# A change to a kernel

A Trainium2 kernel in raw Bass. Each change is traced through the code before it is run; then its result is given, and at the end why.

## The inputs

From the reference program:

~~~python
D_MODEL = 1024
BATCH = 1
SEQ = 256
DEPTH = 2
MEM_LEN = 256
N_EVEN = (DEPTH + 1) // 2
N_ODD = DEPTH // 2
D_FF = 2816
NORM_EPS = 1e-6
ATTN_BLOCK = 128
RET_HEADS = 4
RET_DK = 128
RET_DV = 128
RET_CHUNK = 128
RET_ROPE_BASE = 10000.0
SSM_HEADS = 8
SSM_HEAD_DIM = 64
SSM_D_INNER = SSM_HEADS * SSM_HEAD_DIM
SSM_D_STATE = 64
SSM_GROUPS = 2
SSM_CONV = 4
SSM_CHUNK = 128
SSM_CONV_DIM = SSM_D_INNER + 2 * SSM_GROUPS * SSM_D_STATE
EVEN_SPLITS = (RET_HEADS * RET_DK, RET_HEADS * RET_DK, RET_HEADS * RET_DV, RET_HEADS * RET_DV, SSM_D_INNER, SSM_CONV_DIM, SSM_HEADS)
EVEN_IN = sum(EVEN_SPLITS)
EVEN_MIX = RET_HEADS * RET_DV + SSM_D_INNER
NSA_HEADS = 8
NSA_KV_HEADS = 2
NSA_HEAD_DIM = 64
NSA_CMP_BLOCK = 32
NSA_CMP_STRIDE = 16
NSA_CMP_HIDDEN = 256
NSA_SEL_BLOCK = 64
NSA_TOPN = 16
NSA_WINDOW = 512
NSA_SEL_QBLOCK = 64
NSA_FORCE_SCORE = 1e6
SWA_HEADS = 8
SWA_KV_HEADS = 2
SWA_HEAD_DIM = 64
SWA_WINDOW = 128
ODD_IN = sum(ODD_SPLITS)
XATTN_HEADS = 4
~~~

The reference program's inputs, by name, type and shape:

~~~text
x: float32 [1, 256, 1024]
mem: float32 [1, 256, 1024]
norm_w: float32 [2, 4, 1024]
final_norm_w: float32 [1024]
mem_norm_w: float32 [1024]
ffn_w_gate: float32 [2, 2, 1024, 2816]
ffn_w_up: float32 [2, 2, 1024, 2816]
ffn_w_down: float32 [2, 2, 2816, 1024]
xattn_wq: float32 [2, 1024, 1024]
xattn_wkv: float32 [2, 1024, 2048]
xattn_wo: float32 [2, 1024, 1024]
even_w_in: float32 [1, 1024, 3336]
even_w_out: float32 [1, 1024, 1024]
ssm_conv_w: float32 [1, 4, 768]
ssm_conv_b: float32 [1, 768]
ssm_dt_bias: float32 [1, 8]
ssm_a_log: float32 [1, 8]
ssm_d: float32 [1, 8]
ssm_norm_w: float32 [1, 512]
odd_w_in: float32 [1, 1024, 2072]
odd_w_out: float32 [1, 1024, 1024]
nsa_cmp_pe: float32 [1, 2, 32, 64]
nsa_cmp_w1: float32 [1, 2, 2048, 256]
nsa_cmp_w2: float32 [1, 2, 256, 64]
swa_sinks: float32 [1, 8]
~~~

## The kernel

This version passes the check below. Parts that the changes do not touch are left out, as marked.

~~~python
from contextlib import ExitStack
import numpy as np
import concourse.bass as bass
from concourse import mybir
F32 = mybir.dt.float32
F32R = mybir.dt.float32r
BF16 = mybir.dt.bfloat16
ALU = mybir.AluOpType
ACT = mybir.ActivationFunctionType
AX = mybir.AxisListType
P = 128
SEQ, MEM, D = 256, 256, 1024
TT = SEQ // P
KT = D // P
DFF = 2816
CW = 256
FJ = DFF // CW
CHUNK = KT * CW
EPS = 1e-6
RING = 3
BIG = 1e30
RET_H, DK = 4, 128
# ... lines 23 to 26 left out
HD, NH = 64, 8
N_CMP, CMP_STRIDE, CMP_BLK = 15, 16, 32
# ... lines 29 to 57 left out
    scale = DK ** -0.5
# ... lines 59 to 78 left out
FFN_CHUNKS = 3 * FJ
# ... lines 80 to 88 left out
    for layer in range(2):
# ... lines 90 to 112 left out
def build(nc, d, out):
    at, n_chunks = chunk_plan()
    ctx = ExitStack()
    with ctx:
        def sb(name, shape, dt=F32):
            return ctx.enter_context(nc.sbuf_tensor(name, shape, dt))
        def sem(name):
            return ctx.enter_context(nc.semaphore(name))
        ps = ctx.enter_context(nc.psum_tensor("ps", [P, 8, 512], F32))
        x = sb("x", [P, TT, D])
        xn = sb("xn", [P, TT, D])
        hT = sb("hT", [P, KT, 2, SEQ], F32R)
        hT_hi, hT_lo = hT[:, :, 0, :], hT[:, :, 1, :]
        memT_hi = sb("memT_hi", [P, KT, MEM], F32R)
        memT_lo = sb("memT_lo", [P, KT, MEM], F32R)
        raw = sb("raw", [P, RING, CHUNK])
        w_hi = sb("w_hi", [P, RING, CHUNK], F32R)
        w_lo = sb("w_lo", [P, RING, CHUNK], F32R)
        xk = sb("xk", [P, KT, MEM])
        xv = sb("xv", [P, TT, D])
        norm_w = sb("norm_w_rows", [P, D])
        consts = sb("consts", [P, CONST_W])
        masks_f = xk[:, 0:3, :].rearrange("p a b -> p (a b)")
        masks = sb("masks", [P, MASK_W], BF16)
        msum = sb("msum", [P, 4])
# ... lines 138 to 143 stand in the diff
        small_w_lo = sb("small_w_lo", [P, SMALL_W], F32R)
        conv_w = sb("conv_w", [P, CONV_W, XT])
        conv_b = sb("conv_b", [P, XT])
        head_rows = sb("head_rows", [P, 4, SSM_H])
# ... lines 148 to 154 left out
        def part(at_, shape):
            size = int(np.prod(shape))
            assert at_ + size <= ARENA, (at_, shape)
            v = arena[:, at_:at_ + size]
            if len(shape) == 1:
                return v
            names = "abcde"[:len(shape)]
            sizes = {k: s for k, s in zip(names[1:], shape[1:])}
            return v.rearrange(f"p ({' '.join(names)}) -> p {' '.join(names)}", **sizes)
# ... lines 164 to 174 left out
        ident = const("ident")
        mem_rows = xv[:, :, :]
        raw_in = [sem(f"raw_in{i}") for i in range(RING)]
        hi_done = sem("hi_done")
        lo_done = sem("lo_done")
        chunks_used = sem("chunks_used")
        small_in = sem("small_in")
        x_in = [sem(f"x_in{t}") for t in range(TT)]
        ident_in = sem("ident_in")
        mem_in = sem("mem_in")
        norm_w_in = sem("norm_w_in")
        out_sent = sem("out_sent")
        consts_made = sem("consts_made")
        small_w_set = sem("small_w_set")
        row_done = sem("row_done")
        smalls_split = sem("smalls_split")
        neg_half_set = sem("neg_half_set")
        sq_done = sem("sq_done")
        rstd_done = sem("rstd_done")
        xn_done = sem("xn_done")
        transposed = sem("transposed")
# ... lines 196 to 202 stand in the diff
        gu_hi_done = sem("gu_hi_done")
        gu_done = sem("gu_done")
        oT_hi_done = sem("oT_hi_done")
        oT_done = sem("oT_done")
        kv_read = sem("kv_read")
        act_step, dve_step, pool_step = sem("act_step"), sem("dve_step"), sem("pool_step")
# ... lines 209 to 218 stand in the diff
            kind = name[0]
            if kind == "even":
                s = name[1]
                col = {"q": 0, "k": 512, "v": 1024, "g": 1536, "z": 2048, "x": 2560}[s[0]] + CW * int(s[1])
# ... lines 223 to 245 left out
        def landed(n):
            return 16 * sum(pieces[m] for m in range(n % RING, n + 1, RING))
        def parts_of(n):
            slot = n % RING
            if n in named and named[n][0] == "odd" and named[n][1][0] == "q":
                src = raw[:, slot, :].rearrange("p (k g i c) -> p k g i c", g=2, i=2, c=HD)
                hi, lo = (w[:, slot, :].rearrange("p (k i g c) -> p k i g c", g=2, i=2, c=HD) for w in (w_hi, w_lo))
                return [(hi[:, :, i, :, :], lo[:, :, i, :, :], src[:, :, :, i, :]) for i in range(2)]
            return [(w_hi[:, slot, :], w_lo[:, slot, :], raw[:, slot, :])]
        def slot_k(n, width):
            return raw[:, n % RING, :].rearrange("p (k c) -> p k c", c=width)
        g_act = part(0, [512])
# ... lines 258 to 263 stand in the diff
            xpad = part(0, [XT, SEQ + 3])
            ld = xk[:, :, :].rearrange("p k c -> p (k c)").rearrange("p (t h s) -> p t h s", t=TT, h=SSM_H)
# ... lines 266 to 364 left out
        def small_loads():
            rows = [d["ssm_dt_bias"][0], d["ssm_a_log"][0], d["ssm_d"][0], d["swa_sinks"][0]]
            w_in = {"dt": d["even_w_in"][0][:, EVEN_IN - SSM_H:EVEN_IN], "gate": d["odd_w_in"][0][:, 1280:1304]}
            loads = [(consts[:, P:], d["consts"][:, P:]), (masks_f, d["masks"]),
                     (small_w[:, DT_AT:GATE_AT].rearrange("p (k c) -> p k c", k=KT), w_view(w_in["dt"])),
                     (small_w[:, GATE_AT:GATE_AT + KT * 3 * NH].rearrange("p (k c) -> p k c", k=KT),
                      w_view(w_in["gate"])),
                     (w2[:, 0, :, :], d["nsa_cmp_w2"][0, 0].rearrange("(t p) c -> p t c", p=P)),
                     (w2[:, 1, :, :], d["nsa_cmp_w2"][0, 1].rearrange("(t p) c -> p t c", p=P)),
                     (ssm_nw[:, :], d["ssm_norm_w"][0].partition_broadcast(P))]
            loads += [(head_rows[:, i, :], r.partition_broadcast(P)) for i, r in enumerate(rows)]
            return loads
        def strided_loads():
            loads = [(conv_b[:, :], d["ssm_conv_b"][0].rearrange("(t p) -> p t", p=P))]
            loads += [(conv_w[:, w, :], d["ssm_conv_w"][0, w].rearrange("(t p) -> p t", p=P))
                      for w in range(CONV_W)]
            loads += [(pe_pairs[:, kv, :], d["nsa_cmp_pe"][0, kv].rearrange("(i r) c -> (r c) i", r=2))
                      for kv in range(2)]
            return loads
        SMALL = 16 * (len(small_loads()) + len(strided_loads()))
        @block.sync
        def _(sp):
            def load(n, dst_view, src):
                if n >= RING:
                    sp.wait_ge(lo_done, n - RING + 1)
                sp.dma_start(dst_view, src).then_inc(raw_in[n % RING], 16)
            def named_chunks(first, last):
                for n in range(first, last):
                    if n >= RING:
                        sp.wait_ge(lo_done, n - RING + 1)
                    for (kind, arg), src in pieces_of(named[n]):
                        dst = slot_k(n, arg) if kind == "k" else slot_k(n, CW)[:, :, arg:arg + P]
                        sp.dma_start(dst, src).then_inc(raw_in[n % RING], 16)
            def ffn(layer, which, first=False):
                base = at["ffn", layer, which]
# ... lines 400 to 423 stand in the diff
            for t in range(TT):
                sp.dma_start(x[:, t, :], d["x"][0, t * P:(t + 1) * P, :]).then_inc(x_in[t], 16)
            ffn(0, 0, first=True)
            named_chunks(at["ffn", 0, 0] + FFN_CHUNKS, at["ffn", 0, 1])
            ffn(0, 1)
            named_chunks(at["ffn", 0, 1] + FFN_CHUNKS, at["ffn", 1, 0])
            ffn(1, 0)
            named_chunks(at["ffn", 1, 0] + FFN_CHUNKS, at["ffn", 1, 1])
# ... lines 432 to 438 stand in the diff
        @block.scalar
        def _(act):
            made, steps = [0], [0]
            def step(ins):
                steps[0] += 1
                ins.then_inc(act_step, 1)
                act.wait_ge(act_step, steps[0])
            def hi_upto(limit):
                for n in range(made[0], min(limit, n_chunks)):
                    act.wait_ge(raw_in[n % RING], landed(n))
                    if n >= RING:
                        act.wait_ge(chunks_used, n - RING + 1)
                    for hi, _, src in parts_of(n):
                        ins = nc.scalar.activation(hi, src, ACT.Copy)
                    ins.then_inc(hi_done, 1)
                    made[0] = n + 1
            def squares(v, src, ready, ahead=0, tiles=(0, 1)):
                for t in tiles:
                    if t:
                        hi_upto(ahead)
                    for h in range(2):
                        ready(t, h)
                        squared = ps[:, 2 * t + h, :] if v != 1 else mem_squares[:, t, h, :]
                        nc.scalar.activation(squared, src[:, t, h * 512:(h + 1) * 512], ACT.Square,
                                             scale=D ** -0.5, accum_out=msum[:, 2 * t + h:2 * t + h + 1])\
                          .then_inc(sq_done, 1)
            def evac_hi(w, dst, tiles=(0, 1)):
                for t in tiles:
# ... lines 467 to 474 stand in the diff
                    if v == 0:
# ... lines 476 to 487 stand in the diff
            def kv_chunk(layer, i):
                act.wait_ge(chunks_used, at["kv", layer, i] + 1)
                pv = ps[:, KV_BANK[layer][i], :].rearrange("p (a c) -> p a c", a=2)
                dst = xk[:, 2 * i:2 * i + 2, :] if i < 4 else xv[:, :, (i - 4) * CW:(i - 3) * CW]
                nc.scalar.activation(dst, pv, ACT.Copy).then_inc(kv_read, 1)
                hi_upto(at["kv", layer, i] + 4)
            def ffn(layer, which):
                f, base = 2 * layer + which, at["ffn", layer, which]
                def gate_out(j, used):
                    act.wait_ge(chunks_used, used)
                    if not isinstance(j, int) or j + f:
# ... lines 499 to 505 stand in the diff
                def up_out(j, used):
                    act.wait_ge(chunks_used, used)
                    if not isinstance(j, int) or j + f:
                        act.wait_ge(up_read, j + f * FJ)
                    nc.scalar.activation(up_lo, ps[:, 2:4, SEQ:], ACT.Copy).then_inc(up_copied, 1)
                def hidden(count, dst):
                    act.wait_ge(mult_done, count)
                    nc.scalar.activation(dst, gu.rearrange("p (k c) -> p k c", k=2),
                                         ACT.Copy).then_inc(gu_hi_done, 1)
                def turn(j, between=lambda c: None):
                    def split(m):
                        act.wait_ge(raw_in[m % RING], (j - 1) * 16 + landed(m))
                        act.wait_ge(chunks_used, (j - 1) * 3 + (m - RING + 1))
                        nc.scalar.activation(w_hi[:, m % RING, :], raw[:, m % RING, :], ACT.Copy).then_inc(hi_done, 1)
                    gate_out(j, j * 3 + base)
                    split(base + 2 + RING)
                    silu(j)
                    between(0)
                    up_out(j, j * 3 + (base + 1))
                    split(base + 3 + RING)
                    between(1)
                    act.wait_ge(chunks_used, j * 3 + (base + 2))
                    hidden(j + (f * FJ + 1), gu_hi)
                    split(base + 4 + RING)
# ... lines 530 to 545 stand in the diff
                silu(FJ - 1)
                up_out(FJ - 1, base + FFN_CHUNKS - 2)
                hidden((f + 1) * FJ, gu_hi_last)
# ... lines 549 to 551 left out
            def cross(layer):
                u = 4 * layer
                wq, wo = at["wq", layer, 0], at["wo", layer, 0]
                def queries_read(i):
                    act.wait_ge(chunks_used, wq + i + 1)
                    nc.scalar.activation(cr.q[:, 2 * i:2 * i + 2, :],
                                         ps[:, i % 3, :].rearrange("p (a c) -> p a c", a=2),
                                         ACT.Copy, scale=XD ** -0.5).then_inc(xs_["q_read"], 1)
# ... lines 560 to 805 left out
        def _(dve):
            made, steps, r = [0], [0], [0]
            V = nc.vector
            def step(ins):
                steps[0] += 1
                ins.then_inc(dve_step, 1)
                dve.wait_ge(dve_step, steps[0])
            def lo_upto(limit):
                for n in range(made[0], min(limit, n_chunks)):
                    dve.wait_ge(hi_done, n + 1)
                    for hi, lo, src in parts_of(n):
                        ins = V.tensor_tensor(lo, src, hi.bitcast(F32), ALU.subtract)
                    ins.then_inc(lo_done, 1)
# ... lines 819 to 855 stand in the diff
                    for h in range(2):
                        if t == 0 or h == 0:
                            dve.wait_ge(row_done, 3 * (r[0] - 1) + 2 * t + h + 1)
# ... lines 859 to 873 stand in the diff
                def product(j):
                    dve.wait_ge(silu_done, j + (f * FJ + 1))
                    dve.wait_ge(up_read, j + (f * FJ + 1))
                    if not isinstance(j, int) or j + f:
                        dve.wait_ge(gu_done, j + f * FJ)
                    V.tensor_tensor(gu, g_act, up.rearrange("p m c -> p (m c)"), ALU.mult).then_inc(mult_done, 1)
                def hidden_lo(j, hi, lo):
                    dve.wait_ge(gu_hi_done, j + (f * FJ + 1))
                    V.tensor_tensor(lo, gu.rearrange("p (k c) -> p k c", k=2), hi.bitcast(F32),
                                    ALU.subtract).then_inc(gu_done, 1)
                def turn(j, between=lambda c: None):
                    def split(m):
                        dve.wait_ge(hi_done, (j - 1) * 3 + (m + 1))
                        V.tensor_tensor(w_lo[:, m % RING, :], raw[:, m % RING, :],
                                        w_hi[:, m % RING, :].bitcast(F32), ALU.subtract).then_inc(lo_done, 1)
                    gate_sum(j)
                    split(base + 2 + RING)
                    between(0)
                    up_sum(j)
                    product(j)
                    split(base + 3 + RING)
                    between(1)
                    hidden_lo(j, gu_hi, gu_lo)
                    split(base + 4 + RING)
                    between(2)
                lo_upto(base + 3)
                gate_sum(0)
                lo_upto(base + 4)
                up_sum(0)
                product(0)
# ... lines 904 to 913 stand in the diff
                up_sum(FJ - 1)
                product(FJ - 1)
# ... lines 916 to 922 stand in the diff
                def maxima(h):
                    dve.wait_ge(xs_["s_mm"], u + h + 1)
                    V.tensor_reduce(cr.nmax[:, 2 * h:2 * h + 2], ps[:, 4 + h, :].rearrange("p (t c) -> p t c", t=2),
                                    axis=AX.X, op=ALU.max, negate=True).then_inc(xs_["nmax"], 1)
                def probabilities(h):
                    dve.wait_ge(xs_["p_exp"], 2 * (u + h + 1))
                    step(V.reciprocal(cr.fac[:, 2 * h:2 * h + 2], cr.rs[:, 2 * h:2 * h + 2]))
                    V.tensor_tensor(cr.p[:, h, :, :], cr.p[:, h, :, :],
                                    cr.fac[:, 2 * h:2 * h + 2].unsqueeze(2).to_broadcast([P, 2, MEM]),
                                    ALU.mult).then_inc(xs_["p_done"], 1)
# ... lines 933 to 936 left out
                    probabilities(h - 1)
                probabilities(XH - 1)
# ... lines 939 to 945 stand in the diff
                if i:
                    dve.wait_ge(es["rot_done"], i)
                pair = ps[:, e % 3, :].rearrange("p (t h i two) -> p t h i two", t=TT, h=2, two=2)
                cosr, sinr = const("cos", TT, 64), const("sin", TT, 64)
                for t in range(TT):
                    c, s = (v[:, t, :].unsqueeze(1).to_broadcast([P, 2, 64]) for v in (cosr, sinr))
                    for r, (which, table) in enumerate(((0, c), (1, s), (0, s), (1, c))):
                        ins = V.tensor_tensor(ev.rot[r][:, t, :, :],
                                              pair[:, t, :, :, which], table, ALU.mult)
                ins.then_inc(es["rot_read"], 1)
# ... lines 956 to 1155 left out
            def compress_in():
                dve.wait_ge(os_["pick_mm"], 1)
                for kv in range(2):
                    pairs = ps[:, 4, kv * 256:(kv + 1) * 256].rearrange("p (g n i) -> p g n i", g=2, i=8)
                    for half in range(2):
                        for g in range(2):
                            ins = V.tensor_tensor(
# ... lines 1163 to 1166 left out
                ins.then_inc(os_["xc_done"], 1)
                dve.wait_ge(os_["xc_hi_done"], 1)
                V.tensor_tensor(od.xc_lo, od.xc.rearrange("p k i g n -> p (k i g n)"), od.xc_hi.bitcast(F32),
                                ALU.subtract).then_inc(os_["xc_lo_done"], 1)
            def mem_rows_done(c):
                if c < 2:
                    norm_rows(1, tiles=(c,))
                else:
# ... lines 1175 to 1181 stand in the diff
            even()
# ... lines 1183 to 1191 stand in the diff
            odd()
# ... lines 1193 to 1199 stand in the diff
        def _(pool):
            G = nc.gpsimd
            steps = [0]
            def step(ins):
                steps[0] += 1
# ... lines 1205 to 1214 stand in the diff
                return G.tensor_tensor(dst, tmp, neg_half[:, 0:width], ALU.pow)
            def norm(v):
                for t in range(TT):
                    pool.wait_ge(sq_done, 4 * v + 2 * t + 2)
                    step(G.tensor_scalar(msq[:, t:t + 1], msum[:, 2 * t:2 * t + 1], msum[:, 2 * t + 1:2 * t + 2], EPS,
# ... lines 1220 to 1227 stand in the diff
                for i in range(4):
                    pool.wait_ge(es["rot_read"], i + 1)
                    a, b, c, e = ev.rot
                    dst = ev.q_rot if i < 2 else ev.k_rot
                    for t in range(TT):
# ... lines 1233 to 1235 left out
                        ins = G.tensor_tensor(dst[:, t, hs, 1, :], r[2], r[3], ALU.add)
                    ins.then_inc(es["rot_done"], 1)
# ... lines 1238 to 1246 left out
                G.tensor_tensor(ev.xh[:, 1], ev.xh[:, 1],
                                head_rows[:, 2, :].unsqueeze(2).to_broadcast([P, SSM_H, HP]),
                                ALU.mult).then_inc(es["dx_done"], 1)
# ... lines 1250 to 1253 left out
            def seg_weights(t):
                pool.wait_ge(es["conv_done"], 3)
                pool.wait_ge(es["dta_done"], 1)
# ... lines 1257 to 1263 stand in the diff
            norm(0)
            norm(1)
            pool.wait_ge(small_in, SMALL)
            norm(2)
            even()
            for v in range(3, 10):
                norm(v)
                if v == norm_no(1, 1):
                    pool.wait_ge(hT_done, 4 * SETS["norm", 1, 1] + 4)
                    G.memset(od.kcT, 0.0)
                    G.memset(od.xc_hi_wide[:, 960:].bitcast(F32), 0.0)
                    G.memset(od.xc_lo_wide[:, 960:].bitcast(F32), 0.0).then_inc(os_["zeros_set"], 1)
        @block.tensor
        def _(pe):
            mm = nc.tensor.matmul
# ... lines 1279 to 1282 left out
            def cols(w, n, k, width, lo, hi):
                return w[:, n % RING, k * width + lo:k * width + hi]
            def to_features(n, dst, a_hi, a_lo, tiles=(0, 1), col0=0):
                for m in tiles:
                    lo, hi = col0 + m * P, col0 + (m + 1) * P
                    for k in range(KT):
                        last = product3(dst[:, m * SEQ:(m + 1) * SEQ],
# ... lines 1290 to 1302 stand in the diff
                for t in tiles:
                    ts = slice(t * P, (t + 1) * P)
                    for k in range(KT):
# ... lines 1306 to 1309 left out
            def down(n, a_hi, a_lo, first, final, last_bank=None):
                for t in range(TT):
                    ts = slice(t * P, (t + 1) * P)
                    for h in range(2):
                        if last_bank and t and h:
                            last_bank()
                        for k in range(2):
                            last = product3(ps[:, 4 + 2 * t + h, :], a_hi[:, k, ts], a_lo[:, k, ts],
                                            cols(w_hi, n, k, D, h * 512, (h + 1) * 512),
                                            cols(w_lo, n, k, D, h * 512, (h + 1) * 512),
                                            first and k == 0, final and k == 1)
                        if final and 2 * t + h < 3:
                            last.then_inc(row_done, 1)
# ... lines 1323 to 1355 stand in the diff
                    last = product3(ps[:, 3, 0:SEQ], small_w_hi[:, c0:c0 + P], small_w_lo[:, c0:c0 + P],
                                    hT_hi[:, k, :], hT_lo[:, k, :], k == 0, k == KT - 1)
# ... lines 1358 to 1364 left out
            def ffn(layer, which):
                f, base = 2 * layer + which, at["ffn", layer, which]
# ... lines 1367 to 1384 stand in the diff
                    hidden_down(j + f * FJ, n + 2, first, False)
                turn(1, True)
                with pe.Fori(2, FJ) as j:
# ... lines 1388 to 1727 left out
            def values(r):
# ... lines 1729 to 1737 left out
                for h in range(4):
                    out_ps = ps[64 * (h % 2):64 * (h % 2) + 64, bank, (h // 2) * SEQ:(h // 2 + 1) * SEQ]
                    first = True
                    for w in units:
# ... lines 1742 to 1747 left out
                        first = False
                    if a == 1:
# ... lines 1750 to 1755 stand in the diff
            pe.wait_ge(smalls_split, 1)
            even()
# ... lines 1758 to 1787 left out
~~~

## The check

Each version is built for the chip and then run in the instruction-level simulator with its race detector on. The run must end, and the outputs must be finite and agree with the reference within bounds. A version can fail by a data race, a semaphore race, a deadlock, NaN or inf, wrong values, a read of memory that it has not written, or a refusal by the build. The simulator fills memory that was never written with NaN and refuses most reads of bytes that still belong to an earlier tile.

## Change 1, to the kernel above

~~~diff
--- before.py
+++ after.py
@@ -138,6 +138,8 @@
         msq = sb("msq", [P, 16])
         rstd = sb("rstd", [P, 2])
         neg_half = sb("neg_half", [P, 8])
+        half_rstd = sb("half_rstd", [P, 2])
+        norm_cols = sb("norm_cols", [P, 2 * 4 * KT])
         DT_AT, GATE_AT, SMALL_W = 0, KT * SSM_H, KT * SSM_H + KT * 3 * NH + 120
         small_w = xk[:, :, :].rearrange("p k c -> p (k c)")[:, 1024:1024 + SMALL_W]
         small_w_hi = sb("small_w_hi", [P, SMALL_W], F32R)
@@ -196,7 +198,11 @@
         hT_hi_done = sem("hT_hi_done")
         hT_done = sem("hT_done")
         x_added = sem("x_added")
-        gate_copied, gate_read = sem("gate_copied"), sem("gate_read")
+        gate_copied, gate_read, gate_scaled = sem("gate_copied"), sem("gate_read"), sem("gate_scaled")
+        norm_flat_in, norm_cols_mm, norm_cols_done = sem("norm_flat_in"), sem("norm_cols_mm"), sem("norm_cols_done")
+        first_half_done, cols_hi_done, half_done = sem("first_half_done"), sem("cols_hi_done"), sem("half_done")
+        first_in = sem("first_in")
+        row_mm, row_read = sem("row_mm"), sem("row_read")
         up_copied, up_read = sem("up_copied"), sem("up_read")
         silu_done = sem("silu_done")
         mult_done = sem("mult_done")
@@ -209,10 +215,16 @@
         SETS = {("norm", 0, 0): 0, "mem": 1, ("norm", 0, 1): 2, "mix0": 3, ("norm", 0, 2): 4,
                 ("norm", 0, 3): 5, ("norm", 1, 0): 6, ("norm", 1, 1): 7, ("norm", 1, 2): 8,
                 ("norm", 1, 3): 9}
-        def row_bank(w, t, kh):
-            return 2 * t + kh
         def norm_no(layer, i):
             return 1 + 4 * layer + i if layer or i else 0
+        ROWS = {v: i for i, v in enumerate((1, 2, 3, 6, 7, 9))}
+        HI_SETS = {w: i for i, w in enumerate((SETS["mem"], SETS["norm", 0, 1], SETS["mix0"], SETS["norm", 0, 2],
+                                               SETS["norm", 1, 1], SETS["norm", 1, 2]))}
+        def block_order(w):
+            return [(0, 0), (1, 0), (0, 1), (1, 1)] if w == 0 else [(0, 0), (0, 1), (1, 0), (1, 1)]
+        def norm_col(v, k):
+            c = (v - 1 if v else 0) * KT + k
+            return norm_cols[:, c:c + 1]
         def w_view(ap):
             return ap.rearrange("(k p) c -> p k c", p=P)
         def pieces_of(name):
@@ -258,6 +270,8 @@
         gu = part(512, [512])
         gate_lo, gate, up_lo, up = (part(1024 + 512 * i, [2, SEQ]) for i in range(4))
         mem_squares = part(3072, [TT, 2, 512])
+        rstd_row = part(6144, [SEQ])
+        norm_flat = part(6400, [P])[0:2 * 4 * KT, :]
         gu_hi, gu_lo, gu_hi_last, gu_lo_last = (
             arena_r[:, i * 512:(i + 1) * 512].rearrange("p (k c) -> p k c", k=2) for i in range(4))
         class Even:
@@ -400,24 +414,37 @@
                 gate, up = (d[w][layer, which].rearrange("(k p) (j c) -> j p k c", p=P, c=CW)
                             for w in ("ffn_w_gate", "ffn_w_up"))
                 down = d["ffn_w_down"][layer, which].rearrange("(j k p) c -> j p k c", k=2, p=P)
-                load(base, slot_k(base, CW), gate[0])
+                if first:
+                    for kh in range(2):
+                        ks = slice(4 * kh, 4 * kh + 4)
+                        sp.dma_start(slot_k(base, CW)[:, ks, :], gate[0][:, ks, :])\
+                          .then_inc(raw_in[0] if kh else first_in, 16)
+                else:
+                    load(base, slot_k(base, CW), gate[0])
                 load(base + 1, slot_k(base + 1, CW), up[0])
                 def turn(j):
                     for c, (w, width, row) in enumerate(((gate, CW, j + 1), (up, CW, j + 1), (down, D, j))):
                         n = base + 2 + c
-                        if not (first and isinstance(j, int) and c == 0):
+                        if not (first and isinstance(j, int) and j == 0 and c == 0):
                             sp.wait_ge(lo_done, j * 3 + (n - RING + 1))
-                        sp.dma_start(slot_k(n, width), w[bass.ds(row, 1)].rearrange("a p k c -> (a p) k c"))\
+                        sp.dma_start(slot_k(n, width),
+                                     w[bass.ds(row, 1)].rearrange("a p k c -> (a p) k c"))\
                           .then_inc(raw_in[n % RING], 16)
                 if first:
                     turn(0)
+                    turn(1)
                     sp.dma_start(mem_rows, d["mem"][0].rearrange("(t p) c -> p t c", p=P)).then_inc(mem_in, 16)
-                    for dst, src in small_loads():
-                        sp.dma_start(dst, src).then_inc(small_in, 16)
-                    with nc.allow_non_contiguous_dma(reason="a few KB of per-channel columns"):
-                        for dst, src in strided_loads():
+                    tables = small_loads()
+                    for j in range(2, 6):
+                        turn(j)
+                        for dst, src in tables[3 * (j - 2):3 * (j - 1)]:
                             sp.dma_start(dst, src).then_inc(small_in, 16)
-                with sp.Fori(1 if first else 0, FJ - 1) as j:
+                    for j, (a, b) in ((6, (0, 4)), (7, (4, 7))):
+                        turn(j)
+                        with nc.allow_non_contiguous_dma(reason="a few KB of per-channel columns"):
+                            for dst, src in strided_loads()[a:b]:
+                                sp.dma_start(dst, src).then_inc(small_in, 16)
+                with sp.Fori(8 if first else 0, FJ - 1) as j:
                     turn(j)
                 n = base + FFN_CHUNKS - 1
                 load(n, slot_k(n, D), down[FJ - 1])
@@ -432,7 +459,7 @@
             ffn(1, 1)
             for t in range(TT):
                 for h in range(2):
-                    sp.wait_ge(xn_done, 4 * 9 + 2 * t + h + 1)
+                    sp.wait_ge(xn_done, 4 * ROWS[9] + 2 * t + h + 1)
                     hs = slice(h * 512, (h + 1) * 512)
                     sp.dma_start(out[0, t * P:(t + 1) * P, hs], xn[:, t, hs]).then_inc(out_sent, 16)
             sp.wait_ge(out_sent, 2 * 16 * TT)
@@ -467,8 +494,15 @@
                     for kh in range(2):
                         act.wait_ge(transposed, 4 * w + 2 * t + kh + 1)
                         nc.scalar.activation(dst[:, 4 * kh:4 * kh + 4, t * P:(t + 1) * P],
-                                             ps[:, row_bank(w, t, kh), :].rearrange("p (k c) -> p k c", c=P),
+                                             ps[:, 2 * t + kh, :].rearrange("p (k c) -> p k c", c=P),
                                              ACT.Copy).then_inc(hT_hi_done, 1)
+            def weighted_hi(v, w, blocks):
+                for t, kh in blocks:
+                    act.wait_ge(transposed, 4 * w + block_order(w).index((t, kh)) + 1)
+                    for k in range(4):
+                        nc.scalar.activation(hT_hi[:, 4 * kh + k, t * P:(t + 1) * P],
+                                             ps[:, 2 * t + kh, k * P:(k + 1) * P], ACT.Copy,
+                                             scale=norm_col(v, 4 * kh + k)).then_inc(cols_hi_done, 1)
             def norm(layer, i, ahead=0):
                 v = norm_no(layer, i)
                 def ready(t, h):
@@ -476,12 +510,25 @@
                         act.wait_ge(x_in[t], 16)
                     else:
                         act.wait_ge(x_added, 4 * (v - 2) + 2 * t + h + 1)
-                squares(v, x, ready, ahead)
                 if v == 0:
-                    evac_hi(0, hT_hi, tiles=(0,))
-                    hi_upto(1)
-                    evac_hi(0, hT_hi, tiles=(1,))
+                    act.wait_ge(norm_cols_mm, 1)
+                    nc.scalar.activation(norm_cols[:, :], ps[:, 4, 0:2 * 4 * KT], ACT.Copy).then_inc(norm_cols_done, 1)
+                    act.wait_ge(norm_cols_done, 1)
+                    weighted_hi(0, 0, block_order(0)[:2])
+                    act.wait_ge(first_in, 16)
+                    nc.scalar.activation(w_hi[:, 0, 0:CHUNK // 2], raw[:, 0, 0:CHUNK // 2],
+                                         ACT.Copy).then_inc(first_half_done, 1)
+                    weighted_hi(0, 0, block_order(0)[2:])
+                    act.wait_ge(raw_in[0], landed(0))
+                    nc.scalar.activation(w_hi[:, 0, CHUNK // 2:], raw[:, 0, CHUNK // 2:], ACT.Copy).then_inc(hi_done, 1)
+                    made[0] = 1
+                    squares(0, x, ready)
+                elif i in (0, 3):
+                    w = SETS["norm", layer, i]
+                    weighted_hi(v, w, block_order(w))
+                    squares(v, x, ready)
                 else:
+                    squares(v, x, ready, ahead)
                     evac_hi(SETS["norm", layer, i], hT_hi)
                 if ("norm", layer, i) in FILL:
                     kv_chunk(*FILL["norm", layer, i])
@@ -499,7 +546,7 @@
                         act.wait_ge(gate_read, j + f * FJ)
                     nc.scalar.activation(gate_lo, ps[:, 0:2, SEQ:], ACT.Copy).then_inc(gate_copied, 1)
                 def silu(j):
-                    act.wait_ge(gate_read, j + (f * FJ + 1))
+                    act.wait_ge(gate_scaled, j + (f * FJ + 1))
                     if not isinstance(j, int) or j + f:
                         act.wait_ge(mult_done, j + f * FJ)
                     nc.scalar.activation(g_act, gate.rearrange("p m c -> p (m c)"), ACT.Silu).then_inc(silu_done, 1)
@@ -530,16 +577,23 @@
                     between(2)
                 hi_upto(base + 3)
                 gate_out(0, base + 1)
+                act.wait_ge(row_mm, f + 1)
+                nc.scalar.activation(rstd_row[:, :], ps[:, 3, 0:SEQ], ACT.Copy).then_inc(row_read, 1)
                 hi_upto(base + 4)
                 silu(0)
                 up_out(0, base + 2)
                 hi_upto(base + 5)
                 hidden(f * FJ + 1, gu_hi)
                 if f == 0:
-                    turn(1, lambda c: c and squares(1, mem_rows, lambda t, h: act.wait_ge(mem_in, 16), tiles=(c - 1,)))
-                    turn(2, small_tables)
-                with act.Fori(1 if f else 3, FJ - 1) as j:
-                    turn(j)
+                    for j in range(1, 4):
+                        turn(j)
+                    turn(4, lambda c: c and squares(1, mem_rows, lambda t, h: act.wait_ge(mem_in, 16), tiles=(c - 1,)))
+                    for j in range(5, 9):
+                        turn(j)
+                    turn(9, small_tables)
+                else:
+                    with act.Fori(1, FJ - 1) as j:
+                        turn(j)
                 made[0] = base + FFN_CHUNKS - 1
                 gate_out(FJ - 1, base + FFN_CHUNKS - 3)
                 hi_upto(base + FFN_CHUNKS)
@@ -819,37 +873,42 @@
                     made[0] = n + 1
             def norm_rows(v, ahead=0, tiles=(0, 1)):
                 src = mem_rows if v == 1 else x
-                dve.wait_ge(norm_w_in, 16 * (v + 1))
+                dve.wait_ge(norm_w_in, 16 * (ROWS[v] + 1))
                 for t in tiles:
                     if t:
                         lo_upto(ahead)
                     dve.wait_ge(rstd_done, 2 * v + t + 1)
-                    if v == 1 or v == 2:
-                        dve.wait_ge(transposed, 4 * (v - 1) + 2 * t + 2)
+                    if v == 2:
+                        dve.wait_ge(transposed, 4 * SETS["mem"] + 2 * t + 2)
                     for h in range(2):
                         hs = slice(h * 512, (h + 1) * 512)
                         V.scalar_tensor_tensor(xn[:, t, hs], src[:, t, hs], rstd[:, t:t + 1], norm_w[:, hs],
                                                ALU.mult, ALU.mult).then_inc(xn_done, 1)
+            def weighted_lo(v, w, f, blocks):
+                for t, kh in blocks:
+                    b = block_order(w).index((t, kh))
+                    dve.wait_ge(cols_hi_done, 16 * f + 4 * b + 4)
+                    for k in range(4):
+                        ks, ts = 4 * kh + k, slice(t * P, (t + 1) * P)
+                        ins = V.scalar_tensor_tensor(hT_lo[:, ks, ts], ps[:, 2 * t + kh, k * P:(k + 1) * P],
+                                                     norm_col(v, ks), hT_hi[:, ks, ts].bitcast(F32),
+                                                     ALU.mult, ALU.subtract)
+                    ins.then_inc(hT_done, 1)
             def evac_lo(w, hi, lo, tiles=(0, 1)):
                 for t in tiles:
                     for kh in range(2):
-                        dve.wait_ge(hT_hi_done, 4 * w + 2 * t + kh + 1)
+                        dve.wait_ge(hT_hi_done, 4 * HI_SETS[w] + 2 * t + kh + 1)
                         ks, ts = slice(4 * kh, 4 * kh + 4), slice(t * P, (t + 1) * P)
-                        V.tensor_tensor(lo[:, ks, ts], ps[:, row_bank(w, t, kh), :].rearrange("p (k c) -> p k c", c=P),
+                        V.tensor_tensor(lo[:, ks, ts], ps[:, 2 * t + kh, :].rearrange("p (k c) -> p k c", c=P),
                                         hi[:, ks, ts].bitcast(F32), ALU.subtract).then_inc(hT_done, 1)
             def norm(layer, i, ahead=0):
                 norm_rows(norm_no(layer, i), ahead)
-                if layer == 0 and i == 0:
-                    evac_lo(0, hT_hi, hT_lo, tiles=(0,))
-                    lo_upto(1)
-                    evac_lo(0, hT_hi, hT_lo, tiles=(1,))
-                else:
-                    evac_lo(SETS["norm", layer, i], hT_hi, hT_lo)
+                evac_lo(SETS["norm", layer, i], hT_hi, hT_lo)
             def oT_lo(count, k0, bank):
                 dve.wait_ge(oT_hi_done, count)
                 V.tensor_tensor(hT_lo[:, k0:k0 + 2, :], ps[:, bank, :].rearrange("p (a c) -> p a c", a=2),
                                 hT_hi[:, k0:k0 + 2, :].bitcast(F32), ALU.subtract).then_inc(oT_done, 1)
-            def add_residual(last_chunk, coef, norm=None):
+            def add_residual(last_chunk, coef, norm=None, next_ffn=None):
                 r[0] += 1
                 lo_upto(last_chunk + 2)
                 for t in range(TT):
@@ -859,15 +918,25 @@
                         else:
                             dve.wait_ge(chunks_used, last_chunk + 1)
                         xs = x[:, t, h * 512:(h + 1) * 512]
-                        V.scalar_tensor_tensor(xs, ps[:, 4 + 2 * t + h, :], coef, xs,
+                        by = coef if isinstance(coef, float) else coef[:, t:t + 1]
+                        V.scalar_tensor_tensor(xs, ps[:, 4 + 2 * t + h, :], by, xs,
                                                ALU.mult, ALU.add).then_inc(x_added, 1)
                         if t == 0 and h == 0 and norm in FILL:
                             lo_upto(last_chunk + 3)
+                        if next_ffn is not None and t + h:
+                            layer, i = norm[1], norm[2]
+                            blocks = {(0, 1): [(0, 0)], (1, 0): [(0, 1)], (1, 1): [(1, 0), (1, 1)]}[t, h]
+                            weighted_lo(norm_no(layer, i), SETS[norm], next_ffn, blocks)
             def ffn(layer, which):
                 f, base = 2 * layer + which, at["ffn", layer, which]
                 def gate_sum(j):
                     dve.wait_ge(gate_copied, j + (f * FJ + 1))
                     V.tensor_tensor(gate, gate_lo, ps[:, 0:2, 0:SEQ], ALU.add).then_inc(gate_read, 1)
+                    if isinstance(j, int) and j == 0:
+                        dve.wait_ge(row_read, f + 1)
+                    dve.wait_ge(gate_read, j + (f * FJ + 1))
+                    V.tensor_tensor(gate, gate, rstd_row[:, :].unsqueeze(1).to_broadcast([P, 2, SEQ]),
+                                    ALU.mult).then_inc(gate_scaled, 1)
                 def up_sum(j):
                     dve.wait_ge(up_copied, j + (f * FJ + 1))
                     V.tensor_tensor(up, up_lo, ps[:, 2:4, 0:SEQ], ALU.add).then_inc(up_read, 1)
@@ -904,10 +973,15 @@
                 lo_upto(base + 5)
                 hidden_lo(0, gu_hi, gu_lo)
                 if f == 0:
-                    turn(1)
-                    turn(2, mem_rows_done)
-                with dve.Fori(1 if f else 3, FJ - 1) as j:
-                    turn(j)
+                    for j in range(1, 5):
+                        turn(j)
+                    turn(5, lambda c: c < 2 and mem_rows_done(c))
+                    for j in range(6, 9):
+                        turn(j)
+                    turn(9, lambda c: c == 2 and mem_rows_done(c))
+                else:
+                    with dve.Fori(1, FJ - 1) as j:
+                        turn(j)
                 made[0] = base + FFN_CHUNKS - 1
                 gate_sum(FJ - 1)
                 lo_upto(base + FFN_CHUNKS)
@@ -916,7 +990,9 @@
                 hidden_lo(FJ - 1, gu_hi_last, gu_lo_last)
                 if f == 0:
                     evac_lo(SETS["mem"], memT_hi, memT_lo)
-                add_residual(base + FFN_CHUNKS - 1, 0.5, ("norm", layer + which, 1 - which))
+                dve.wait_ge(half_done, 2 * f + 2)
+                add_residual(base + FFN_CHUNKS - 1, half_rstd, ("norm", layer + which, 1 - which),
+                             f + 1 if f == 1 else None)
             def cross(layer):
                 u = 4 * layer
                 wq, wo = at["wq", layer, 0], at["wo", layer, 0]
@@ -939,7 +1015,7 @@
                 lo_upto(wq + 6)
                 for h in range(XH):
                     oT_lo(OT_BASE[f"cross{layer}"] + h + 1, 2 * h, h)
-                add_residual(wo + 3, 1.0, ("norm", layer, 3))
+                add_residual(wo + 3, 1.0, ("norm", layer, 3), 2 * layer + 1)
             def rotate(e, i):
                 E = at["even", "x0"]
                 dve.wait_ge(chunks_used, E + e + 1)
@@ -1175,7 +1251,7 @@
                     dve.wait_ge(consts_made, 1)
                     V.tensor_tensor(small_w_lo[:, :], small_w, small_w_hi[:, :].bitcast(F32),
                                     ALU.subtract).then_inc(smalls_split, 1)
-            norm(0, 0)
+            weighted_lo(0, 0, 0, block_order(0))
             ffn(0, 0)
             norm(0, 1)
             lo_upto(at["even", "x0"] + 3)
@@ -1183,9 +1259,7 @@
             norm(0, 2, ahead=at["wq", 0, 0] + 1)
             lo_upto(at["wq", 0, 0] + 3)
             cross(0)
-            norm(0, 3)
             ffn(0, 1)
-            norm(1, 0)
             ffn(1, 0)
             norm(1, 1)
             lo_upto(at["odd", ODD_ORDER[0]] + 3)
@@ -1193,7 +1267,6 @@
             norm(1, 2, ahead=at["wq", 1, 0] + 1)
             lo_upto(at["wq", 1, 0] + 3)
             cross(1)
-            norm(1, 3)
             ffn(1, 1)
             norm_rows(9)
         @block.gpsimd
@@ -1205,10 +1278,10 @@
                 ins.then_inc(pool_step, 1)
                 pool.wait_ge(pool_step, steps[0])
             def load_norm_w(v):
-                if v:
-                    pool.wait_ge(xn_done, 4 * v)
+                if ROWS[v]:
+                    pool.wait_ge(xn_done, 4 * ROWS[v])
                 src = d["mem_norm_w"] if v == 1 else d["final_norm_w"] if v == 9 else \
-                    d["norm_w"][(v - 1) // 4, (v - 1) % 4] if v else d["norm_w"][0, 0]
+                    d["norm_w"][(v - 1) // 4, (v - 1) % 4]
                 pool.dma_start(norm_w[:, :], src.partition_broadcast(P)).then_inc(norm_w_in, 16)
             def inv_rms(dst, tmp, src, width, count):
                 step(G.tensor_scalar(tmp, src, 1.0 / count, EPS, ALU.mult, ALU.add))
@@ -1220,8 +1293,12 @@
                                          ALU.add, ALU.add))
                     G.tensor_tensor(rstd[:, t:t + 1], msq[:, t:t + 1], neg_half[:, 0:1],
                                     ALU.pow).then_inc(rstd_done, 1)
-                if v < 9:
-                    load_norm_w(v + 1)
+                if v in (0, 4, 5, 8):
+                    pool.wait_ge(rstd_done, 2 * v + 2)
+                    G.tensor_scalar(half_rstd[:, :], rstd[:, :], 0.5, None, ALU.mult).then_inc(half_done, 2)
+                later = [u for u in ROWS if ROWS[u] == sum(r <= v for r in ROWS)]
+                if later and (v == 0 or v in ROWS):
+                    load_norm_w(later[0])
             def even():
                 pool.wait_ge(x_added, 4)
                 G.memset(ev.xpad[:, :, 0:CONV_W - 1], 0.0).then_inc(es["xpad_zero"], 1)
@@ -1257,7 +1334,7 @@
                 for h in range(SSM_H):
                     G.tensor_scalar(ev.ld[:, t, h, :], const("after"),
                                     ev.dta[:, 8 * t + h:8 * t + h + 1], None, ALU.mult).then_inc(es["ld_done"], 1)
-            load_norm_w(0)
+            pool.dma_start(norm_flat[:, :], d["norm_w"].rearrange("l i (k p) -> (l i k) p", p=P)).then_inc(norm_flat_in, 16)
             G.memset(neg_half[:, :], -0.5).then_inc(neg_half_set, 1)
             pool.wait_ge(neg_half_set, 1)
             G.memset(small_w[:, SMALL_W - 120:], 0.0).then_inc(small_w_set, 1)
@@ -1290,13 +1367,15 @@
                                         cols(w_hi, n, k, CW, lo, hi), cols(w_lo, n, k, CW, lo, hi),
                                         a_hi[:, k, :], a_lo[:, k, :], k == 0, k == KT - 1)
                 return last
-            def to_features_wide(n, bank0):
+            def wide_hi(n, bank0, tiles=(0, 1), ks=range(KT)):
+                for m in tiles:
+                    for k in ks:
+                        mm(ps[:, bank0 + m, :], cols(w_hi, n, k, CW, m * P, (m + 1) * P),
+                           hT[:, k, :, :].rearrange("p a c -> p (a c)"), start=k == 0, stop=False)
+            def wide_lo(n, bank0):
                 for m in range(2):
-                    lo, hi = m * P, (m + 1) * P
                     for k in range(KT):
-                        mm(ps[:, bank0 + m, :], cols(w_hi, n, k, CW, lo, hi),
-                           hT[:, k, :, :].rearrange("p a c -> p (a c)"), start=k == 0, stop=False)
-                        last = mm(ps[:, bank0 + m, SEQ:], cols(w_lo, n, k, CW, lo, hi), hT[:, k, 0, :],
+                        last = mm(ps[:, bank0 + m, SEQ:], cols(w_lo, n, k, CW, m * P, (m + 1) * P), hT[:, k, 0, :],
                                   start=False, stop=k == KT - 1)
                 return last
             def to_tokens(n, dst, width, a_hi, a_lo, col0=0, tiles=(0, 1)):
@@ -1323,33 +1402,39 @@
                 return last
             def used(ins):
                 return ins.then_inc(chunks_used, 1)
-            def transposes(w, ready, tiles=(0, 1)):
-                for t in tiles:
-                    for kh in range(2):
-                        ready(t, kh)
-                        for k in range(4):
-                            c = (4 * kh + k) * P
-                            last = nc.tensor.transpose(ps[:, row_bank(w, t, kh), k * P:(k + 1) * P],
-                                                       xn[:, t, c:c + P], ident)
-                        last.then_inc(transposed, 1)
+            def transposes(w, ready, src=xn):
+                for t, kh in block_order(w):
+                    ready(t, kh)
+                    for k in range(4):
+                        c = (4 * kh + k) * P
+                        last = nc.tensor.transpose(ps[:, 2 * t + kh, k * P:(k + 1) * P],
+                                                   src[:, t, c:c + P], ident)
+                    last.then_inc(transposed, 1)
             def mem_turned():
                 pe.wait_ge(gate_read, FJ)
                 pe.wait_ge(up_read, FJ)
-                transposes(SETS["mem"], lambda t, kh: pe.wait_ge(xn_done, 8))
+                transposes(SETS["mem"], lambda t, kh: pe.wait_ge(xn_done, 4 * ROWS[1] + 2 * t + kh + 1))
             def norm(v, key):
                 def ready(t, kh):
-                    pe.wait_ge(xn_done, 4 * v + 2 * t + kh + 1)
+                    if v in ROWS:
+                        pe.wait_ge(xn_done, 4 * ROWS[v] + 2 * t + kh + 1)
+                    elif v:
+                        pe.wait_ge(x_added, 4 * (v - 2) + 2 * t + kh + 1)
+                    else:
+                        pe.wait_ge(x_in[t], 16)
                     if v == 2:
                         pe.wait_ge(hT_done, 4 * SETS["mem"] + 2 * t + kh + 1)
+                src = xn if v in ROWS else x
                 if key in FILL:
                     layer, i = FILL[key]
                     pe.wait_ge(x_added, 4 * (v - 2) + 1)
                     kv_half(layer, i, 0)
-                    transposes(SETS[key], ready)
+                    transposes(SETS[key], ready, src)
                     used(kv_half(layer, i, 1))
                 else:
-                    transposes(SETS[key], ready)
-                pe.wait_ge(hT_done, 4 * SETS[key] + 4)
+                    transposes(SETS[key], ready, src)
+                if v in ROWS:
+                    pe.wait_ge(hT_done, 4 * SETS[key] + 4)
             def small_features(w0, width):
                 for k in range(KT):
                     c0 = w0 + k * width
@@ -1367,18 +1452,41 @@
                 def hidden_down(j, n, first, final):
                     pe.wait_ge(gu_done, j)
                     used(down(n, gu_hi_last if final else gu_hi, gu_lo_last if final else gu_lo, first, final))
+                w, v = SETS["norm", layer, 3 * which], norm_no(layer, 3 * which)
+                pe.wait_ge(hT_done, 4 * w + (3 if f else 2))
+                if f:
+                    pe.wait_ge(hi_done, base + 1)
+                else:
+                    pe.wait_ge(first_half_done, 1)
+                wide_hi(base, 0, ks=range(4))
+                pe.wait_ge(hT_done, 4 * w + 4)
+                pe.wait_ge(hi_done, base + 1)
+                wide_hi(base, 0, ks=range(4, KT))
                 pe.wait_ge(lo_done, base + 1)
-                used(to_features_wide(base, 0))
+                used(wide_lo(base, 0))
+                pe.wait_ge(rstd_done, 2 * v + 2)
+                for t in range(TT):
+                    last = mm(ps[:, 3, t * P:(t + 1) * P], rstd[:, t:t + 1].to_broadcast([P, P]), ident,
+                              start=True, stop=True)
+                last.then_inc(row_mm, 1)
+                pe.wait_ge(hi_done, base + 2)
+                wide_hi(base + 1, 2, tiles=(0,))
+                pe.wait_ge(row_read, f + 1)
+                wide_hi(base + 1, 2, tiles=(1,))
                 pe.wait_ge(lo_done, base + 2)
-                used(to_features_wide(base + 1, 2))
+                used(wide_lo(base + 1, 2))
                 def turn(j, first):
                     n = base + 2
                     pe.wait_ge(gate_read, j + f * FJ)
+                    pe.wait_ge(hi_done, j * 3 + (n + 1 - 3))
+                    wide_hi(n, 0)
                     pe.wait_ge(lo_done, j * 3 + (n + 1 - 3))
-                    used(to_features_wide(n, 0))
+                    used(wide_lo(n, 0))
                     pe.wait_ge(up_read, j + f * FJ)
+                    pe.wait_ge(hi_done, j * 3 + (n + 2 - 3))
+                    wide_hi(n + 1, 2)
                     pe.wait_ge(lo_done, j * 3 + (n + 2 - 3))
-                    used(to_features_wide(n + 1, 2))
+                    used(wide_lo(n + 1, 2))
                     pe.wait_ge(lo_done, j * 3 + (n + 3 - 3))
                     if first and 0 < f < 3:
                         pe.wait_ge(kv_read, 8 + f)
@@ -1750,6 +1858,9 @@
                         last = mm(out_ps, od.vc[0:N_CMP, g, :], od.pcT[0:N_CMP, 4 * g + h, :], start=False, stop=True)
                 last.then_inc(os_["pv_mm"], 1)
             pe.wait_ge(ident_in, 16)
+            pe.wait_ge(norm_flat_in, 16)
+            nc.tensor.transpose(ps[:, 4, 0:2 * 4 * KT], norm_flat[:, :], ident[0:2 * 4 * KT, 0:2 * 4 * KT])\
+              .then_inc(norm_cols_mm, 1)
             norm(0, ("norm", 0, 0))
             ffn(0, 0)
             norm(2, ("norm", 0, 1))
~~~

### Trace

1. The hunks in order.
- New SBUF: `half_rstd`, `norm_cols` [128, 64].
- New semaphores: `gate_scaled`, `norm_flat_in`, `norm_cols_mm`, `norm_cols_done`, `first_half_done`, `cols_hi_done`, `half_done`, `first_in`, `row_mm`, `row_read`.
- `row_bank` goes. `ROWS`, `HI_SETS`, `block_order` and `norm_col` arrive.
- Arena: `rstd_row` at 6144, `norm_flat` at 6400.
- sync: chunk 0 loads in two halves; turns 0 to 7 are unrolled with the tables between them; the `xn_done` wait before the output stores uses `ROWS[9]`.
- scalar: `weighted_hi`; for norms 0, 4, 5, 8, `squares` now comes after the evacuation; `silu` waits on `gate_scaled`; `rstd_row` is copied from bank 3; turns 1 to 9 are unrolled for f=0.
- vector: `weighted_lo`, the rstd multiply in `gate_sum`, `half_rstd` as residual coefficient, `norm(0,0)`, `norm(0,3)`, `norm(1,0)`, `norm(1,3)` removed.
- gpsimd: `norm_flat` load, `half_rstd`, row weights only for `ROWS`.
- tensor: `wide_hi`/`wide_lo`, transposes of raw `x`, the rstd row matmul into bank 3, the transpose of `norm_flat` into bank 4.

2. The column indices. `norm_flat` row is (4l+i)·8+k, and `norm_col` uses (v-1)·8+k. Norm 0 gives 0..7, v=4 gives 24..31 (layer 0, i=3), v=5 gives 32 (layer 1, i=0), v=8 gives 56 to 63. The transpose of [64,128] gives [128,64] in `ps[:, 4, 0:64]`. PE waits `norm_flat_in` 16 and `ident_in`; ACT waits `norm_cols_mm`, and waits on its own `norm_cols_done` before use. DVE reads the columns only after `cols_hi_done`, later than that. The writer is named at each read.

3. The algebra. x is transposed raw and weighted per feature; rstd per token is due on gate and up. The gate is multiplied by `rstd_row`. Up is not, so the token's rstd is owed on the down output, which `half_rstd[:, t:t+1]` applies together with 0.5. Matmul of `rstd[:, t:t+1].to_broadcast([P, P])` with `ident` gives out[m,n]=rstd[n], the row wanted. Its second `start=True` clears bits of bank 3, not data. The values are consistent.

4. `ROWS` counts. v=1 waits for weights 16, v=2 for 32, v=9 for 96. `load_norm_w` is issued after v=0 (gives 1), v=1 (2), 2 (3), 3 (6), 6 (7), 7 (9). The xn waits are 4·ROWS, matching `norm_rows`. `HI_SETS` counts mem 0, then 1, 2 (mix0), 3, 4, 5. These agree.

5. PE's first matmuls for f=0. `transposes(0, ...)` runs in `block_order(0)`: (0,0), (1,0), (0,1), (1,1), in banks `2 * t + kh` = 0, 2, 1, 3. Then PE does `pe.wait_ge(hT_done, 4 * w + (3 if f else 2))`, which is 2, and `pe.wait_ge(first_half_done, 1)`, and then `wide_hi(base, 0, ks=range(4))`. Which banks does that write? `ps[:, bank0 + m, :]` with m in (0, 1): banks 0 and 1. hT_done 2 covers blocks (0,0) and (1,0), that is banks 0 and 2. Bank 1 still holds block (0,1).

6. Is bank 1 read by then? ACT runs `weighted_hi(0, 0, block_order(0)[:2])`, the first half copy with `first_half_done`, and only then `weighted_hi(0, 0, block_order(0)[2:])`, whose first four activations read `ps[:, 1, ...]`. DVE's block index 2 waits `cols_hi_done` 12, later still. No wait in PE between `first_half_done` and the m=1 matmuls covers those reads. PE may write bank 1 while ACT reads it, or before, so the transposed x would be overwritten. The wait for `hT_done, 4 * w + 4` stands after the first `wide_hi`. This is an unordered write against reads in one bank and all quadrants, which the Trainium skill's PSUM page names as a collision between engines.

7. For f=1 and above, does the same hold? There `block_order` is (0,0), (0,1), (1,0), (1,1), and hT_done 4w+3 covers banks 0, 1, 2. Banks 0 and 1 are free of weighted reads, and the k 0..3 inputs are (0,0) and (1,0), both done. That particular access is sound for f ≥ 1.

8. The moved `squares`. Its body still has `squared = ps[:, 2 * t + h, :] if v != 1 else mem_squares[:, t, h, :]`, a line no hunk alters. Before the change it ran ahead of the transposes, which overwrote the scratch. Now for v=0 it runs after `weighted_hi` and the chunk copy. ACT writes banks 0, 1, 2, 3 waiting only on `x_in[t]`. DVE's `weighted_lo` reads those banks after `cols_hi_done`, with no ACT wait on `hT_done`. PE meanwhile accumulates gate chunk 0 in banks 0 and 1 and waits for `rstd_done` only after `wide_lo(base, 0)`. So ACT writes Square results into the banks where the gate sums are held, with nothing ordering them.

9. Could an ACT wait close step 8? For v=4, 5, 8 `ready` waits `x_added, 4 * (v - 2) + 2 * t + h + 1`, which DVE gave before its later `weighted_lo` blocks, and transposes also waited on it. For block (1,1) DVE gives x_added first and reads bank 3 afterwards. ACT's squares into bank 3 follow `weighted_hi` only. The same race returns at every such norm. It stays open.

10. Remaining places. `row_mm` writes bank 3 after hT_done 4w+4, and `rstd_done` follows all squares, so that write is ordered. Up tile 1 waits `row_read`. `gate_sum` for j=0 waits `row_read`; `gate_scaled` orders SiLU. `half_rstd` is written with `then_inc(half_done, 2)`, counts 2, 4, 6, 8 match `2 * f + 2`. The Trainium skill gives 1 as the compute increment, so an increment of 2 carries a small doubt about the build. No operand has two PSUM inputs: `weighted_lo` reads one PSUM tensor, one column scalar and one SBUF tensor. The bound `ARENA` is among the lines left out, so 6400+128 cannot be checked. No cycle shows: PE's transposes, for which ACT waits ahead of `squares`, come before PE's wait on rstd, and that wait is met by `squares`.

11. Weighing. Steps 5, 6 and 8 give conflicts in PSUM banks 0 to 3 in the very first FFN, on every run, as no semaphore orders them. Wrong values would follow too, but the detector should meet the race first. A refusal by the build is a minor alternative. The forecast is a data race.

Verdict before the run: it fails with a data race (chance of passing: 3 in 100).

### Result

The version failed with a data race.

~~~text
PsumBankConflict: PSUM bank conflict (core 0): Activation WRITE(ps) and the earlier DVE READ(ps) both use PSUM bank 0, partitions 0-31, and nothing orders them: the earlier instruction is DVE instruction #4 and engine Activation is only synchronized with DVE instructions through #0.
Prior Instruction I-1688 : DVE TensorScalarPtr out=[dt.float32r@hT_set+1792:[[4096, 128], [1, 128]]] in=[dt.float32@ps_set+384:[[4096, 128], [1, 128]], dt.float32@norm_cols_set+3:[[64, 128], [1, 1]], dt.float32@hT_set+1536:[[4096, 128], [1, 128]]] op0=AluOpType.mult reverse0=False op1=AluOpType.subtract reverse1=False apply_transpose=False is_tensor_scalar_addr=False is_scalar_tensor_tensor=True is_tensor_tensor_scan=False negate_second_output=False  update:S[hT_done]++1
Current Instruction I-451 : ACT Activation wait:S[x_in0]>=16 out=[dt.float32@ps_set:[[4096, 128], [1, 512]], dt.float32@msum_set:[[4, 128], [1, 1]]] in=[dt.float32@x_set:[[2048, 128], [1, 512]], 0, 0.03125, 0] func=ActivationFunctionType.Square  update:S[sq_done]++1
~~~

## Trying a fix

Step 8 found it: I-451 is the `x_in0` Square into bank 0; I-1688 is `weighted_lo` reading `ps_set+384`, column `norm_cols_set+3`. Scratch for norms 0, 4, 5, 8 must leave PSUM. Step 6's bank 1 fault needs early blocks in banks 0 and 1.

~~~diff
--- before.py
+++ after.py
@@ -486,5 +486,5 @@
                     for h in range(2):
                         ready(t, h)
-                        squared = ps[:, 2 * t + h, :] if v != 1 else mem_squares[:, t, h, :]
+                        squared = ps[:, 2 * t + h, :] if v in ROWS and v != 1 else mem_squares[:, t, h, :]
                         nc.scalar.activation(squared, src[:, t, h * 512:(h + 1) * 512], ACT.Square,
                                              scale=D ** -0.5, accum_out=msum[:, 2 * t + h:2 * t + h + 1])\
@@ -502,5 +502,5 @@
                     for k in range(4):
                         nc.scalar.activation(hT_hi[:, 4 * kh + k, t * P:(t + 1) * P],
-                                             ps[:, 2 * t + kh, k * P:(k + 1) * P], ACT.Copy,
+                                             ps[:, block_order(w).index((t, kh)), k * P:(k + 1) * P], ACT.Copy,
                                              scale=norm_col(v, 4 * kh + k)).then_inc(cols_hi_done, 1)
             def norm(layer, i, ahead=0):
@@ -891,5 +891,5 @@
                     for k in range(4):
                         ks, ts = 4 * kh + k, slice(t * P, (t + 1) * P)
-                        ins = V.scalar_tensor_tensor(hT_lo[:, ks, ts], ps[:, 2 * t + kh, k * P:(k + 1) * P],
+                        ins = V.scalar_tensor_tensor(hT_lo[:, ks, ts], ps[:, b, k * P:(k + 1) * P],
                                                      norm_col(v, ks), hT_hi[:, ks, ts].bitcast(F32),
                                                      ALU.mult, ALU.subtract)
@@ -1408,5 +1408,5 @@
                     for k in range(4):
                         c = (4 * kh + k) * P
-                        last = nc.tensor.transpose(ps[:, 2 * t + kh, k * P:(k + 1) * P],
+                        last = nc.tensor.transpose(ps[:, block_order(w).index((t, kh)), k * P:(k + 1) * P],
                                                    src[:, t, c:c + P], ident)
                     last.then_inc(transposed, 1)
~~~

Squares of norms 0, 4, 5 and 8 go to `mem_squares`, which no printed FFN line reads, so `ps` keeps the transposed blocks and gate sums. For set 0 the first two blocks take banks 0 and 1, so `hT_done` 2 covers both banks of the first `wide_hi`; other sets keep their banks. The new risk is arena words shared with left-out views, though `x_added` and `transposed` stand after the preceding phase. A hidden second fault is possible; passing is likely. Chance of passing: 84 in 100.

The patched version passed the check.

The run confirms that the two parts of the patch, the scratch and the bank numbers, pass together; the patched version was not run on a chip. It tested no hunk alone, so the bank renumbering for set 0 is not proven by itself. The patch cures the fault: the scratch leaves `ps`, and no wait is added. The words "must" and "needs" before the run were too strong: waits that put the Squares after DVE's reads and before PE's gate sums, and PE's first write of bank 1 after the reads of block (0,1), would also meet the rule. It gives up no part of the change and no overlap; `mem_squares` serves five norms instead of one. The printed lines show no other place to mend.

## Why change 1 failed

The deciding rule, from the message and the Trainium skill's PSUM page, is that two engines on one bank and quadrant must be ordered. In the kernel before change 1 the squares ran first: the transposes waited on `xn_done`, which needs `rstd_done`, which needs `sq_done`. By that page a chip overlapping the two accesses raises `PSUM_COLLISION`, and the read returns wrong data; Squares could also overwrite gate sums in banks 0 and 1.

The trace in hindsight. The forecast was right, and step 8 decided it. The second fault, in steps 5 and 6, was not reported by any run; by the code it is real, and numbering norm 0's banks by `block_order` removes it from the patched version. At the later norms of step 9, the race with DVE is on banks 2 and 3: `weighted_hi` ends behind the last `x_added`, which follows DVE's reads of banks 0 and 1. On those two banks the Squares still meet PE's gate sums, so the "sound" of step 7 holds against the weighted reads but not against these Squares. The `mem_squares` scratch removes both. The build accepted `then_inc(half_done, 2)`, and the 6400+128 arena bound held, since the run reached simulation; step 10 had left both open.

To carry over. When an instruction that reads or writes PSUM is moved, even one whose output is thrown away, list which other engines use the same bank and quadrants around its new place, and find the chain of waits that orders each of those accesses against it.
